# Hybrid attention layer, routed expert feed-forward and final RMS norm

A Trainium2 kernel in Tile, and a series of changes to it. Each change is traced through the code, then its result is given.

After attention and the router, the kernel keeps one row per token in `X2_d` and runs 32 expert jobs over 24 row lists of 128 rows. Five buffers `xgs` hold the lists: indirect gathers fill them, `trans_x` and `evac_x` turn them into the operands `xh` and `xl`, `gate_up` and `down` run the expert, and the list's rows are scattered to `Y_d`; the last three lists stay on chip in `kept`. `final` loads the two rows of each token from `Y_d`, adds the kept rows through one-hot matmuls in PSUM, and normalises. `tc.manual_schedule` fixes the instruction order of the PE, Pool, Activation and DVE engines, while the tile framework records every tile access, emits the semaphores and hands out slots per tag. PSUM is split into eight one-bank tiles: three `s`, two `pt`, one `pv` and two `pj`.

## The inputs

The reference program's inputs, by name, type and shape:

~~~text
x: float32 [1, 1024, 1024]
w_in: float32 [1, 1024, 3080]
b_forget: float32 [1, 8]
attn_norm: float32 [1, 1024]
out_norm_dil: float32 [1, 512]
out_norm_fox: float32 [1, 512]
w_out: float32 [1, 1024, 1024]
ffn_norm: float32 [1, 1024]
w_router_group: float32 [1, 1024, 4]
b_router_group: float32 [1, 4]
w_router_expert: float32 [1, 1024, 32]
b_router_expert: float32 [1, 32]
w_expert_gate: float32 [1, 32, 1024, 256]
w_expert_up: float32 [1, 32, 1024, 256]
w_expert_down: float32 [1, 32, 256, 1024]
rel_bias: float32 [32, 8]
final_norm: float32 [1024]
~~~

## The kernel

This version passes the check below. Parts that the changes do not touch are left out, as marked.

~~~python
import math
from contextlib import ExitStack
import numpy as np
import concourse.bass as bass
import concourse.tile as tile
from concourse import mybir
from concourse._compat import with_exitstack
from concourse.masks import make_identity
F32 = mybir.dt.float32
F32R = mybir.dt.float32r
BF = mybir.dt.bfloat16
I32 = mybir.dt.int32
AF = mybir.ActivationFunctionType
ALU = mybir.AluOpType
AX = mybir.AxisListType
PSUM = bass.MemoryType.PSUM
DRAM = bass.MemoryType.DRAM
P = 128
T = 1024
D = 1024
NT = T // P
KT = D // P
NE = 32
FE = 256
EPS = 1e-6
NEG = -1e30
BIG = 3e38
RW = 1152
RC = 288
NR = 8
FIX1 = 1
GA = 0
KS = 1
GQ = lambda nc: nc.gpsimd
NW = 0
DV = 0
HS, HQ = 1, 1
EC, PL = 1, ()
LH = 0
S1 = 1
AHD = ("r2 r3", "r4 r5", "s0 r6 r7", "r8 d6", "d0 d1", "d2 d3", "r9", "d4 d5")
LATE = ("r10",)
FIX2 = 1
XF = (0, 0, 1, 1, 0, 0, 1, 2)
FSE, FSO = 25, 25
BT = 8
ORD = ((0, 1, 2, 3), (1, 2, 3, 0))
F7 = 41
NK = 3
SP = 1
# ... lines 51 to 53 left out
AHEAD = 4
ND = 7
EV = 0
OOB = 4 * T
@with_exitstack
def hymba_layer(ctx, tc, x, w_in, b_forget, attn_norm, out_norm_dil, out_norm_fox, w_out, ffn_norm,
# ... lines 60 to 64 left out
    dram = ctx.enter_context(tc.tile_pool(name="dram", bufs=1, space=DRAM))
    const = ctx.enter_context(tc.tile_pool(name="const", bufs=1))
    bigp = ctx.enter_context(tc.tile_pool(name="bigp", bufs=4))
    ps = ctx.enter_context(tc.tile_pool(name="ps", bufs=1, space=PSUM))
    def bank(tag, bufs):
        return ps.tile([P, 512], F32, tag=tag, name=tag, bufs=bufs)
    b_s = lambda: bank("s", 3)
    b_pt = lambda: bank("pt", 2)
    b_pv = lambda: bank("pv", 1)
    b_pj = lambda: bank("pj", 2)
    R_d = dram.tile([8, RW], F32, name="R_d")
    G_d = dram.tile([8, P, RW], F32, name="G_d")
    C_d = dram.tile([8, T], F32, name="C_d")
    O_d = dram.tile([T, D], F32, name="O_d")
    XD_d = dram.tile([T, D], F32, name="XD_d")
    X2_d = dram.tile([T, D + 4], F32, name="X2_d")
    Y_d = dram.tile([2 * T, D], F32, name="Y_d")
    def bc_rows(src, n):
        return bass.AP(tensor=src.tensor, offset=src.offset, ap=[[0, P], [1, n]])
    def split(hi, lo, src, eng=None):
        ins = nc.scalar.activation(hi, src, AF.Copy)
        (eng or nc.vector).tensor_tensor(lo, src, hi, op=ALU.subtract)
        return ins
    warm = const.tile([P, 1], F32, name="warm")
    nc.vector.memset(warm, 1.0)
    nc.scalar.activation(warm, warm, AF.Sqrt)
    ident = const.tile([P, P], F32, name="ident")
    make_identity(nc, ident)
    identb = const.tile([P, P], BF, name="identb")
    nc.vector.tensor_copy(identb, ident)
    maskb = const.tile([P, P], BF, name="maskb")
    tri = const.tile([P, P], F32, name="tri")
    ones = const.tile([P, P], F32, name="ones")
    onesb = const.tile([P, P], BF, name="onesb")
    stri = const.tile([P, P], BF, name="stri")
    jp = const.tile([P, P], F32, name="jp")
# ... lines 101 to 106 left out
    zeros = const.tile([P, P], F32, name="zeros")
    nc.vector.memset(zeros, 0.0)
    ssg = const.tile([P, 2, 4, NT], F32, name="ssg")
    rso = const.tile([P, 2, NT], F32, name="rso")
    hT = [bigp.tile([P, 4, T], F32R, tag="big", name=f"hT{i}") for i in range(4)]
    hTh = lambda kt: hT[kt // 4][:, kt % 4, :]
    hTl = lambda kt: hT[2 + kt // 4][:, kt % 4, :]
    wp = ctx.enter_context(tc.tile_pool(name="wst", bufs=1))
    raw_d, want = {}, []
    queued = []
    def hold(d, ins):
        tc.add_manual_dep(d.ins, ins.name,
                          mybir.DependencyInfo(mybir.DependencyClass.Sync, mybir.DependencyReason.DATA),
                          reason="bounded DMA backlog")
    def wload(dst, src, behind=None):
        d = nc.sync.dma_start(dst, src)
        queued.append(d.ins)
        if len(queued) > AHEAD:
            hold(d, queued[-1 - AHEAD])
        if behind is not None:
            hold(d, behind)
    NRING = 9
    def expert(i):
        q, c = divmod(i, 4)
        return 2 * q + (0, 16, 17, 1)[c]
    half = lambda tag: wp.tile([P, 2, 4, FE], F32, tag=tag, name="ring", bufs=2)
    ring = []
    def load_r(n, behind=None):
        if n >= 2 * NE:
            return
        i, h = divmod(n, 2)
        e = expert(i)
        for i, w in enumerate((w_gate, w_up)):
            wload(ring[n % NRING][:, i], w[e][h * 512:(h + 1) * 512, :].rearrange("(k p) f -> p k f", p=P), behind)
    with ExitStack() as actx:
        ap = actx.enter_context(tc.tile_pool(name="attn", bufs=1))
        gain = wp.tile([P, D], F32, tag="q2", name="gain", bufs=2)
        xpair = []
        def load_x(t):
            if t % 2 == 0:
                xpair.append(wp.tile([P, 2, D], F32, tag="q1", name="xt", bufs=2))
            xt = xpair[-1][:, t % 2]
            nc.sync.dma_start(xt, x[t * P:(t + 1) * P, :])
            return xt
        def norm_in(t, xt):
            sq = ap.tile([P, D], F32, tag="on", name="sq", bufs=1)
            ss = ap.tile([P, 1], F32, tag="nm", name="ss", bufs=8)
            nc.scalar.activation(sq, xt, AF.Square, accum_out=ss)
            rs = ap.tile([P, 1], F32, tag="nm", name="rs", bufs=8)
# ... lines 156 to 158 left out
            h = ap.tile([P, D], F32, tag="prob", name="h", bufs=4)
# ... lines 160 to 167 left out
        def bias_table():
            rb = ap.tile([P, P], F32, tag="pth", name="rb", bufs=3)
# ... lines 170 to 172 left out
            at = ap.tile([4, P], F32, tag="pth", name="at", bufs=3)
            nc.gpsimd.iota(at, pattern=[[1, P]], base=0, channel_multiplier=-32, allow_small_or_imprecise_dtypes=True)
            rn = ap.tile([4, P], F32, tag="pth", name="rn", bufs=3)
            nc.vector.tensor_scalar(rn, at, 0.0, NEG, op0=ALU.is_ge, op1=ALU.mult)
            nc.vector.scalar_tensor_tensor(rn, at, 8.0, rn, op0=ALU.is_lt, op1=ALU.mult)
            oh = ap.tile([P, 3, RC], F32, tag="prob", name="oh", bufs=4)
            nc.sync.dma_start(oh, onehot[0:P])
            on = ap.tile([4, 3, RC], F32, tag="prob", name="on", bufs=4)
            nc.sync.dma_start(on, onehot[P:P + 4])
            L = wp.tile([P, 3, RC], F32, tag="q1", name="L", bufs=2)
            M = ap.tile([P, RC], F32, tag="on", name="M", bufs=1)
# ... lines 184 to 198 left out
        def load_w(c0, cn, kts=KT, k0=0, spare=False, eng=None, extra=0):
            raw = wp.tile([P, kts, cn + extra], F32, tag="wraw", name="wraw", bufs=2)
# ... lines 201 to 205 left out
            if spare:
                hi = ap.tile([P, kts, cn], F32R, tag="bias", name="whi", bufs=2)
                lo = ap.tile([P, kts, cn], F32R, tag="bias", name="wlo", bufs=2)
            else:
                hl = wp.tile([P, 2, kts, cn], F32R, tag="whl", name="whl", bufs=2)
# ... lines 211 to 213 left out
        lf = ap.tile([P, 8, NT], F32, name="lf")
        bfb = ap.tile([P, 8], F32, name="bfb")
        nc.sync.dma_start(bfb, bc_rows(b_forget, 8))
        def forget_sum():
            tmp = ap.tile([P, 8, NT], F32, name="ftmp")
# ... lines 219 to 225 left out
            lfa = ap.tile([P, 8, NT], F32, name="lfa")
# ... lines 227 to 232 left out
            nct = ap.tile([64, P], F32, tag="prob", name="nct", bufs=4)
            nc.vector.tensor_scalar(nct, bk[:64, :P], -1.0, None, op0=ALU.mult)
            nc.sync.dma_start(C_d.rearrange("h (t j) -> (h t) j", j=P), nct)
        def load_v(quad):
            c0 = (1024 if quad < 2 else 2560) + (quad % 2) * 256
            return [load_w(c0, 256, 4, k0, extra=0 if quad else 8) for k0 in (0, 4)]
# ... lines 239 to 253 left out
        def new_v():
            return ap.tile([P, NT, 4, P], F32R, tag="vq", name="vq")
        def q_cols(pair):
            fox, j = divmod(pair, 4)
            return fox * 1536 + j * P
        def proj_qk(pair, wq=None):
            qb = q_cols(pair)
            both = [wp.tile([P, 2, T], F32R, tag=n, name=n, bufs=2) for n in ("q1", "q2", "k2")]
# ... lines 262 to 285 left out
        def load_bias(pair, hd):
            fox, j = divmod(pair, 4)
            h = 2 * j + hd
            bias = ap.tile([P, T], F32, tag="bias", name="bias", bufs=2)
            if fox:
                nc.sync.dma_start(bias, bass.AP(tensor=C_d.tensor, offset=C_d.offset + h * T, ap=[[0, P], [1, T]]))
            else:
                nc.sync.dma_start(G_d[h], bass.AP(tensor=R_d.tensor, offset=R_d.offset + h * RW, ap=[[0, P], [1, RW]]))
                nc.sync.dma_start(bias, bass.AP(tensor=G_d.tensor, offset=G_d.offset + h * P * RW + 127,
                                                ap=[[RW - 1, P], [1, T]]))
            return bias
        def scores(pr, fox, qk, bias, den, hd, st):
            q1, q2, k2 = qk
            for qq in range(2):
# ... lines 300 to 302 left out
                pt_ = ap.tile([P, T], F32, tag="prob", name="prob", bufs=4)
                nm = None
                for c0, n in ([(0, 384), (384, 256)] if qi == 4 else [(c, min(512, nk - c)) for c in range(0, nk, 512)]):
# ... lines 306 to 313 left out
                    nm2 = ap.tile([P, 1], F32, tag="nm", name="nm", bufs=8)
# ... lines 315 to 324 left out
        def values(pr, vq, vh, oT, hd, st):
            def trans_q(jj, qq, tp):
                diag = jj == st
                for kk in range(2):
                    kb = 2 * jj + kk
                    if diag and kk == 1:
                        if qq == 0:
                            continue
                        o = 256
                    else:
                        o = kk * 256 + qq * P
                    nc.tensor.transpose(tp[:, o:o + P], pr[qq][:, kb * P:(kb + 1) * P], ident)
            def trans(jj, tp=None):
                diag = jj == st
                if tp is None:
                    tp = b_pt()
                    trans_q(jj, 0, tp)
                trans_q(jj, 1, tp)
                n = 384 if diag else 512
                pth = ap.tile([P, 512], F32R, tag="pth", name="pth", bufs=3)
                ptl = ap.tile([P, 512], F32R, tag="ptl", name="ptl", bufs=3)
                split(pth[:, :n], ptl[:, :n], tp[:, :n])
                return pth, ptl
# ... lines 348 to 371 left out
            ol = ap.tile([64, 256], F32, tag="ol", name="ol", bufs=2)
            nc.scalar.activation(ol, pv[64:128, :256], AF.Copy)
            nc.vector.tensor_tensor(oT[hd * 64:hd * 64 + 64, st * 256:(st + 1) * 256], pv[0:64, :256], ol, op=ALU.add)
        def finish_pair(pair, oT, den):
            rden = ap.tile([P, NT, 2], F32, tag="rden", name="rden", bufs=2)
            nc.vector.reciprocal(rden, den)
            on = ap.tile([P, NT, 2, 64], F32, tag="on", name="on", bufs=1)
# ... lines 379 to 389 left out
            for t in range(NT):
                sc = ap.tile([P, P], F32, tag="sc", name="sc", bufs=2)
# ... lines 392 to 400 left out
        def load_wo(half):
            for k in range(4):
                raw = wp.tile([P, D], F32, tag="wraw", name="woraw", bufs=2)
                r0 = (half * 4 + k) * P
                nc.sync.dma_start(raw, w_out[r0:r0 + P, :])
                hi, lo, g = wo[2 * half][:, k, :], wo[2 * half + 1][:, k, :], gO[:, half, k:k + 1]
                nc.scalar.activation(hi, raw, AF.Copy, scale=g)
                nc.vector.scalar_tensor_tensor(lo, raw, g, hi.bitcast(F32), op0=ALU.mult, op1=ALU.subtract)
        def out_dil():
            load_wo(0)
            nxt = None
            xts_ = [wp.tile([P, 2, D], F32, tag=tag, name="xtd", bufs=2) for tag in ("q2", "k2")]
            ohl = wp.tile([P, 2, 2, 512], F32R, tag="q1", name="odhl", bufs=2)
            for t in range(NT + 1):
                cur = nxt
                if t < NT:
                    rows = slice(t * P, (t + 1) * P)
                    ot = wp.tile([P, 512], F32, tag="wraw", name="otd", bufs=2)
# ... lines 419 to 465 left out
        gT = const.tile([P, KT], F32, name="gT")
        nc.sync.dma_start(gT, ffn_norm.rearrange("o (k p) -> p (o k)", p=P))
        gO = const.tile([P, 2, 4], F32, name="gO")
# ... lines 469 to 475 left out
        def run_fill(upto):
            nonlocal fdone
            while fill is not None and fdone < upto:
                fdone += 1
                next(fill, None)
        def values_of(u, pr):
            p, hd, st = u
            if st == first and hd == 0:
                oTs[p] = ap.tile([P, T], F32, tag="oT", name="oT", bufs=1)
            yield from values(pr, vqs[p // 2], (p % 2) * 2 + hd, oTs[p], hd, st)
            if st == last and hd == 1:
                finish_pair(p, oTs[p], dens[p])
        nfill, fsteps, steps = 0, 1, 0
        pend = None
        for u in units + [None]:
            sc = iter(())
            if u is not None:
                p, hd, st = u
                if hd == 0 and st == first:
                    run_fill(999)
                    dens[p] = ap.tile([P, NT, 2], F32, tag="den", name="den", bufs=2)
# ... lines 497 to 521 left out
            if u is not None and hd == 0 and st == first:
# ... lines 523 to 531 left out
                else:
                    wo = [bigp.tile([P, 4, D], F32R, tag="big", name=f"wo{i}") for i in range(4)]
                    fill, nfill, fsteps = out_dil(), 24, F7
        run_fill(999)
    mw = ctx.enter_context(tc.tile_pool(name="mw", bufs=1))
    rdp = ctx.enter_context(tc.tile_pool(name="rdp", bufs=1))
    def row(name, i):
        pool, tag = ((mw, "row"), (wp, "wraw"))[i % 2]
        return pool.tile([P, D + 4], F32, tag=tag, name=name, bufs=2)
    big_pair = lambda name: bigp.tile([P, 2, 2, 4, FE], F32, tag="big", name=name)
    big_gw = lambda name: bigp.tile([P, 2, 2, 2, 512], F32R, tag="big", name=name)
    pairA = big_pair("rpairA")
    gws = [big_gw("gw0")]
    rdx_ = bigp.tile([P, 2, 2, D], F32, tag="big", name="rdx")
# ... lines 546 to 551 left out
    def load_d(e, behind=None):
        if e % ND < 4:
            rd = rdp.tile([P, 2, D], F32, tag="rd", name="rd", bufs=4)
        else:
            rd = rdx[e % ND - 4]
        wload(rd, w_down[expert(e)].rearrange("(k p) f -> p k f", p=P), behind)
        raw_d[e] = rd
    def split_quarter(raw, m, eng=None):
        w, q = gws[m // 2 % 2][:, m % 2], m % 2
        src = raw[:, :, 2 * q:2 * q + 2, :].rearrange("p i k f -> p k i f")
        hi, lo = (w[:, i].rearrange("p k (i f) -> p k i f", f=FE) for i in range(2))
        split(hi, lo, src, eng)
    def split_half(n, eng=None, load=True):
        if n < 2 * NE:
            for q in range(2):
                split_quarter(ring[n % NRING], 2 * n + q, (nc.gpsimd, None)[q] if eng == 'mix' else eng)
            if n and load:
                want.append(n + NRING)
                while len(want) > (LAG if n >= LAG0 else 0):
                    load_r(want.pop(0))
    def gather(xg, src_ix):
        return nc.gpsimd.indirect_dma_start(out=xg, out_offset=None, in_=X2_d[:, :],
                                     in_offset=bass.IndirectOffsetOnAxis(ap=src_ix, axis=0),
                                     bounds_check=T - 1, oob_is_err=False)
    def trans_x(xg):
        tps = []
        for g in range(2):
            tp = b_pt()
            for j in range(4):
                kt = 4 * g + j
                nc.tensor.transpose(tp[:, j * P:(j + 1) * P], xg[:, kt * P:(kt + 1) * P], ident)
            tps.append(tp)
        return tps
    def evac_x(tp, j, g):
        side = j % 3 == 1
        xt = [x_[g][:, :, 0::3] if side else x_[g][:, :, 1:3] for x_ in (xh, xl)]
        src = lambda k: tp[:, k * P:(k + 1) * P].rearrange("p (b c) -> p b c", b=2)
        for k in range(4):
            nc.scalar.activation(xt[0][:, k], src(k), AF.Copy, scale=gT[:, 4 * g + k:4 * g + k + 1])
        for k in range(4):
            nc.vector.scalar_tensor_tensor(xt[1][:, k], src(k), gT[:, 4 * g + k:4 * g + k + 1], xt[0][:, k].bitcast(F32),
                                           op0=ALU.mult, op1=ALU.subtract)
    def after(*ins):
        st = ExitStack()
        for i in ins:
            st.enter_context(tc.issue_after(i))
        return st
    dstM = const.tile([P, 3, 8], I32, name="dstM")
    srcM = const.tile([P, 3, 8], I32, name="srcM")
    srcF = const.tile([P, 3, 2], I32, name="srcF")
    eqA = const.tile([P, 2, 8], F32, name="eqA")
    L = mw.tile([P, NT, 40], F32, name="Lg")
    mx = mw.tile([P, NT, 2, 8], F32, name="mx")
    with tc.tile_pool(name="p4", bufs=1) as p4:
        rraw = rdp.tile([P, KT, 40], F32, tag="rd", name="rraw", bufs=4)
# ... lines 607 to 610 left out
        wr = p4.tile([P, KT, 80], F32R, name="wr")
# ... lines 612 to 616 left out
        br = p4.tile([P, 40], F32, name="br")
# ... lines 618 to 620 left out
        io = const.tile([P, P], F32, name="io")
        nc.gpsimd.iota(io, pattern=[[1, P]], base=0, channel_multiplier=0, allow_small_or_imprecise_dtypes=True)
        dst1 = p4.tile([P, NT, 2], F32, name="dst1")
        nc.gpsimd.iota(dst1, pattern=[[2 * P, NT], [1, 2]], base=-OOB, channel_multiplier=2,
                       allow_small_or_imprecise_dtypes=True)
        table = b_pv()
        acc = const.tile([P, NT + 1, NE], BF, name="acc")
        nc.vector.memset(acc[:, 0, :], 0.0)
        sgn = p4.tile([P, NE], F32, name="sgn")
        nc.vector.memset(sgn, 1.0)
        for down_ in (slice(1, 16, 2), slice(16, 32, 2)):
            nc.vector.memset(acc[0:1, 0, down_], 1.0 - P)
            nc.vector.memset(sgn[:, down_], -1.0)
        tm = p4.tile([P, 2, 8], F32, name="tm")
        nc.vector.memset(tm, 0.0)
        E_k = const.tile([P, NT, 2], F32, name="E_k")
        POS = const.tile([P, NT, 2], F32, name="POS")
        VALS = const.tile([P, NT, 2, 2], F32R, name="VALS")
        rs2 = p4.tile([P, NT], F32, name="rs2")
        rms2 = p4.tile([P, NT], F32, name="rms2")
        def load_o(g):
            ot = rdp.tile([P, 4, 512], F32, tag="rd", name="ot", bufs=4)
            nc.sync.dma_start(ot, O_d[g * 512:(g + 1) * 512, 512:].rearrange("(t p) c -> p t c", p=P))
            return [ot[:, t] for t in range(4)]
        def norm_o(t, ot):
            nc.scalar.activation(ot, ot, AF.Copy, scale=rso[:, 1, t:t + 1])
            oh_ = p4.tile([P, 512], F32R, tag="oTh", name="oTh", bufs=2)
            ol_ = p4.tile([P, 512], F32R, tag="oTl", name="oTl", bufs=2)
            tp = b_pt()
            for j in range(4):
                nc.tensor.transpose(tp[:, j * P:(j + 1) * P], ot[:, j * P:(j + 1) * P], ident)
            split(oh_, ol_, tp)
            return oh_, ol_
        def load_xd(t):
            xt = row("x4", t)
            nc.sync.dma_start(xt[:, 0:D], XD_d[t * P:(t + 1) * P, :])
            return xt
        hi_done = {}
        def out_proj(t, o, x2):
            rows = slice(t * P, (t + 1) * P)
            oh_, ol_ = o
            ss = p4.tile([P, 2], F32, tag="ss", name="ss", bufs=2)
# ... lines 663 to 686 left out
        def router(t, x2):
            hs = []
            for g in range(2):
# ... lines 690 to 693 left out
                hx = p4.tile([P, 4, 2, P], F32R, tag="h2", name="h2", bufs=2)
# ... lines 695 to 703 left out
            ls = p4.tile([80, 256], F32, tag="ls", name="ls", bufs=1)
# ... lines 705 to 711 left out
        V = nc.vector
        V.tensor_copy(VALS, dst1[:, :, :, None].to_broadcast([P, NT, 2, 2]))
        meta = p4.tile([P, NT, 4], F32, name="meta")
        V.memset(meta, 0.0)
        def gates():
            Q = GQ(nc)
            tl = lambda shape, name: p4.tile([P] + shape, F32, name=name)
# ... lines 719 to 739 left out
        def route(t):
            tl = lambda shape, name, dt=F32: p4.tile([P] + shape, dt, tag=name, name=name, bufs=1 if name in ("pm", "Os", "sel4") else 2)
# ... lines 742 to 759 left out
            O = tl([2, NE], "Ohot")
# ... lines 761 to 777 left out
            for k in range(2):
                po = p4.tile([P, P], F32R, tag=f"po{k}", name=f"po{k}", bufs=1)
# ... lines 780 to 834 left out
        with after(tab_done.ins):
            for _ in range(NW):
                nc.tensor.matmul(b_pj()[:, 0:NT * 40], ident, L.rearrange("p t e -> p (t e)"), start=True, stop=True)
        tab = table[:, 0:NE].rearrange("p (b q o) -> p b o q", b=2, o=2)
        LO, HI, ALL = slice(0, 64), slice(64, P), slice(0, P)
        V.tensor_scalar(eqA, tab[:, 0], 0.0, None, op0=ALU.is_equal)
        V.tensor_tensor(tm[HI, 0], eqA[HI, 0], tab[LO, 1, 0], op=ALU.mult)
        V.tensor_tensor(tm[LO, 1], eqA[LO, 1], tab[HI, 1, 1], op=ALU.mult)
        V.scalar_tensor_tensor(dstM[:, 0:2], tm, float(OOB), tab[:, 0], op0=ALU.add, op1=ALU.add)
        for h in range(2):
            rows = (HI, LO)[h]
            V.tensor_scalar(dstM[rows, 2], tab[rows, 1, h], float(OOB), None, op0=ALU.add)
        V.tensor_scalar(srcM, dstM, 1, None, op0=ALU.logical_shift_right)
        idx_ready = V.tensor_scalar(srcF, srcM[:, :, 0:2], T - 1, None, op0=ALU.min)
        if S1:
            with after(idx_ready.ins, e2_done):
                split_half(1, None, False)
    def load_y():
        yys = []
        for i in range(NT // 2):
            yy = bigp.tile([P, 2, 2, D], F32, tag="big", name="fy")
            for k in range(2):
                t = 2 * i + k
                nc.sync.dma_start(yy[:, k], Y_d[2 * t * P:2 * (t + 1) * P, :].rearrange("(p k) c -> p k c", k=2))
                yys.append(yy[:, k])
        return yys
    early = {}
    def combine_kept(t, bks, ks):
        for n, bk in enumerate(bks):
            for i in ks:
                for q in range(2):
                    nc.tensor.matmul(bk, hots[i // 2][:, i % 2, t], kept[i][:, q, n * 512:(n + 1) * 512],
                                     start=(i + q == 0), stop=(i == NK - 1 and q == 1))
    def final(combine):
        yys = load_y()
        for yy in yys:
            nc.gpsimd.tensor_tensor(yy[:, 0, :], yy[:, 0, :], yy[:, 1, :], op=ALU.add)
        def finish_out(t):
            o, ss = yys[t][:, 0, :], sss[t]
            nc.vector.reciprocal(ss, ss)
            halves = [slice(0, D)] if t < NT - 1 else [slice(0, 512), slice(512, D)]
            for c in halves:
                (nc.gpsimd if t in PL and combine else nc.vector).scalar_tensor_tensor(
                    o[:, c], o[:, c], ss, gain_l[:, c], op0=ALU.mult, op1=ALU.mult)
                nc.sync.dma_start(out[t * P:(t + 1) * P, c], o[:, c])
        sss = []
        for t, yy in enumerate(yys):
            o = yy[:, 0, :]
            if combine:
                bks = early.pop(t, None)
                ks = range(NK - 2 if bks else 0, NK)
                if bks is None:
                    bks = [(b_pj, b_s, b_pt)[t % 3]() for _ in range(2)]
                combine_kept(t, bks, ks)
                for n, bk in enumerate(bks):
                    c = slice(n * 512, (n + 1) * 512)
                    nc.vector.tensor_tensor(o[:, c], o[:, c], bk, op=ALU.add)
            if t:
                finish_out(t - 1)
            ss = mo.tile([P, 1], F32, tag="fss", name="fss", bufs=3)
            if t < NT - 1:
                nc.scalar.activation(yy[:, 1, :], o, AF.Square, accum_out=ss)
            else:
                s2 = [mo.tile([P, 1], F32, tag="gate", name="fs2", bufs=2) for _ in range(2)]
                for n in range(2):
                    c = slice(n * 512, (n + 1) * 512)
                    nc.scalar.activation(yy[:, 1, c], o[:, c], AF.Square, accum_out=s2[n])
                nc.vector.tensor_tensor(ss, s2[0], s2[1], op=ALU.add)
            nc.scalar.activation(ss, ss, AF.Sqrt, scale=1.0 / D, bias=epsT)
            sss.append(ss)
        finish_out(NT - 1)
    mo = ctx.enter_context(tc.tile_pool(name="mo", bufs=1))
    xh, xl = ([mo.tile([P, 4, 4, 64], F32R, name=f"{n}{g}") for g in range(2)] for n in ("xh", "xl"))
    def gate_up(gu, c0, h):
        for k in range(4):
            kt = 4 * h + k
            wh, wl = (gws[h][:, k // 2, i, k % 2] for i in range(2))
            ah, al = (a[h][:, k].rearrange("p b c -> p (b c)")[:, c0:c0 + P] for a in (xh, xl))
            nc.tensor.matmul(gu, ah, wh, start=(kt == 0), stop=False)
            nc.tensor.matmul(gu, ah, wl, start=False, stop=False)
            nc.tensor.matmul(gu, al, wh, start=False, stop=(kt == KT - 1))
    def gate_cols(parts):
        gs = mo.tile([P, 2], F32, tag="gate", name="gate", bufs=2)
        for to, xg, rows, first, mask in parts:
            g = gs[to]
            nc.scalar.activation(g[:, 0:1], xg[rows, D:D + 1], AF.Copy, scale=1.0 if mask is None else mask[rows])
            nc.vector.tensor_scalar(g[:, 1:2], xg[rows, D + 2:D + 3], first[rows], xg[rows, D + 1:D + 2],
                                    op0=ALU.mult, op1=ALU.add)
        return gs
    def act_mul(gu, gs):
        sg = mo.tile([P, FE], F32, tag="sg", name="sg", bufs=1)
        nc.scalar.activation(sg, gu[:, 0:256], AF.Silu, scale=gs[:, 0:1])
        nc.vector.scalar_tensor_tensor(sg, sg, gs[:, 1:2], gu[:, 256:512], op0=ALU.mult, op1=ALU.mult)
        return sg
    def trans_h(hm):
        tp = b_pv()
        for j in range(2):
            nc.tensor.transpose(tp[:, j * P:(j + 1) * P], hm[:, j * P:(j + 1) * P], ident)
        ht = mo.tile([P, 256], F32, tag="ht", name="ht", bufs=1)
        nc.scalar.activation(ht, tp[:, :256], AF.Copy)
        return ht
    def down(ht, rd, parts):
        bks = []
        for n in range(2):
            bks.append(b_s())
            for j in range(2):
                nc.tensor.matmul(bks[n], ht[:, j * P:(j + 1) * P], rd[:, j, n * 512:(n + 1) * 512],
                                 start=(j == 0), stop=(j == 1))
        for of, xg, rows, w in parts:
            for n in range(2):
                y = xg[rows, n * 512:(n + 1) * 512]
                if w is None:
                    nc.vector.tensor_tensor(y, y, bks[n][of], op=ALU.add)
                else:
                    nc.vector.scalar_tensor_tensor(y, y, w[rows], bks[n][of], op0=ALU.mult, op1=ALU.add)
    def scatter(y, dst_ix):
        return nc.gpsimd.indirect_dma_start(out=Y_d[:, :], out_offset=bass.IndirectOffsetOnAxis(ap=dst_ix, axis=0),
                                     in_=y, in_offset=None, bounds_check=2 * T - 1, oob_is_err=False)
    def overflow_list():
        cb = b_pj()
        nc.tensor.matmul(cb[:NE, 0:NO], acc[:, NT, :], onesb[:, 0:NO], start=True, stop=False)
        nc.tensor.matmul(cb[:NE, 0:NO], acc[:, 0, :], nob, start=False, stop=True)
        nc.tensor.matmul(cb[:NE, NO:2 * NO], acc[:, 0, :], nob, start=True, stop=True)
        yield None
        lim = mo.tile([NE, 7], F32, name="lim")
        nc.gpsimd.iota(lim, pattern=[[P, 7]], base=P, channel_multiplier=0, allow_small_or_imprecise_dtypes=True)
        more = mo.tile([NE, 7], F32, name="more")
        nc.vector.tensor_tensor(more, cb[:NE, 0:7], lim, op=ALU.is_gt)
        ov = mo.tile([NE, 1], F32, name="ov")
        nc.vector.tensor_reduce(ov, more, axis=AX.X, op=ALU.add)
        desc = mo.tile([NE, 1], F32, name="desc")
        nc.vector.tensor_scalar(desc, cb[:NE, NO:NO + 1], 0.0, None, op0=ALU.is_gt)
        cm = mo.tile([NE, NO], BF, name="cm")
# ... lines 968 to 970 left out
        shb = mo.tile([NE, NE], BF, name="shb")
        nc.vector.scalar_tensor_tensor(shb, jp[:NE, :NE], 0.0, sh, op0=ALU.is_equal, op1=ALU.add)
        yield None
        pc = b_pj()
        nc.tensor.matmul(pc[:NE, 0:NO], shb, cm, start=True, stop=True)
        yield None
        conf = mo.tile([NE, 1], F32, name="conf")
        nc.vector.tensor_scalar(conf, pc[:NE, 0:1], 1.5 * P, None, op0=ALU.is_gt)
        nc.vector.tensor_tensor(ov, ov, conf, op=ALU.add)
        ovb = mo.tile([NE, NO], BF, name="ovb")
        nc.vector.tensor_copy(ovb, ov.to_broadcast([NE, NO]))
        yield None
        sb_ = b_pj()
        nc.tensor.matmul(sb_[:NE, 0:NO], stri[:NE, :NE], ovb, start=True, stop=True)
        yield None
        stt = mo.tile([NE, 1], F32, name="stt")
        nc.vector.tensor_copy(stt, sb_[:NE, 0:1])
        en = mo.tile([NE, 1], F32, name="en")
# ... lines 989 to 991 left out
        ind = mo.tile([NE, NO], BF, name="ind")
        nc.vector.scalar_tensor_tensor(ind, io[:NE, 0:NO], en, i1, op0=ALU.is_lt, op1=ALU.mult)
        vals = mo.tile([NE, 4, P], BF, tag="ht", name="vals", bufs=1)
# ... lines 995 to 1006 left out
        nov = mo.tile([P, 1], F32, name="nov")
        nc.vector.tensor_reduce(nov, lst[:, 2, :], axis=AX.X, op=ALU.add)
        novi = mo.tile([P, 1], I32, name="novi")
        nc.vector.tensor_copy(novi, nov)
        rr = mo.tile([P, 1], F32, name="rr")
        nc.vector.memset(rr, 0.0)
        over.extend((lst, novi, rr))
    RI = (0, 2, 1)
    gsrc = lambda j: (srcF if j < 5 else srcM)[:, RI[j % 3], j // 3:j // 3 + 1]
    hts = {}
    xgs = [row(f"xg{i}", i) for i in range(4)] + [mo.tile([P, D + 4], F32, name="xg4")]
    NX = len(xgs)
    gd = [gather(xgs[j], gsrc(j)) for j in range(NX)]
    for i, op in enumerate(LATE):
        (load_r if op[0] == "r" else load_d)(int(op[1:]), gd[GA].ins if i >= LH else None)
    for g, tp in enumerate(trans_x(xgs[0])):
        evac_x(tp, 0, g)
    par = mo.tile([P, 3, 8], I32, name="par")
    nc.vector.tensor_scalar(par, dstM, 1, None, op0=ALU.bitwise_and)
    firstM = mo.tile([P, 3, 8], F32, name="firstM")
    nc.vector.tensor_scalar(firstM, par, 0, None, op0=ALU.is_equal)
    mkA = mo.tile([P, 2, 8], F32, name="mkA")
    nc.vector.tensor_scalar(mkA, eqA, -1.0, 1.0, op0=ALU.mult, op1=ALU.add)
    fA1 = mo.tile([P, 8], F32, name="fA1")
    nc.vector.tensor_copy(fA1, firstM[:, 1])
    nc.vector.memset(fA1[0:64], 1.0)
    epsT = mo.tile([P, 1], F32, name="epsT")
    nc.vector.memset(epsT, EPS)
    tok0 = mo.tile([P, NT], F32, name="tok0")
    nc.gpsimd.iota(tok0, pattern=[[P, NT]], base=0, channel_multiplier=0, allow_small_or_imprecise_dtypes=True)
    srcL = mo.tile([P, NK], F32, name="srcL")
    rel = mo.tile([P, NK, NT], F32, name="rel")
    kept, hots, over = [], [], []
    NO = 24
    nob = mo.tile([P, NO], BF, name="nob")
    nc.vector.memset(nob, -1.0)
    hms = {}
    ET = mybir.EngineType
    with tc.manual_schedule(engines={ET.PE, ET.Pool, ET.Activation, ET.DVE}):
        def job(i):
            q, c = divmod(i, 4)
            x0, xq, x1 = (xgs[(3 * q + k) % NX] for k in range(3))
            f0, f1, fq = (firstM[:, k, q:q + 1] for k in range(3))
            m0, m1 = (mkA[:, k, q:q + 1] for k in range(2))
            e0, e1 = (eqA[:, k, q:q + 1] for k in range(2))
            return ((((ALL, x0, ALL, f0, m0),), ((ALL, x0, ALL, f0),), 64),
                    (((LO, x0, HI, f0, e0), (HI, xq, HI, fq, None)), ((LO, x0, HI, None), (HI, xq, HI, fq)), 128),
                    (((LO, xq, LO, fq, None), (HI, x1, LO, f1, e1)), ((LO, xq, LO, fq), (HI, x1, LO, f1)), 0),
                    (((ALL, x1, ALL, f1, m1),), ((ALL, x1, ALL, fA1[:, q:q + 1]),), 64))[c]
        def finish(i, ht):
            q, c = divmod(i, 4)
            j = 3 * q + c - 1
            if c and 0 < j < 3 * 8 - 4:
                gather(xgs[(j + 4) % NX], gsrc(j + 4))
            down(ht, raw_d.pop(i), job(i)[1])
            if c:
                y = xgs[j % NX][:, 0:D]
                if j < 3 * 7:
                    sc = scatter(y, dstM[:, RI[c - 1], q:q + 1])
                    if j >= 3 * 7 - HS:
                        hold(sc, queued[-HQ])
                else:
                    if i == NE - 2:
                        hts[0] = trans_h(hms.pop(NE - 1))
                    yk = wp.tile([P, 2, D], F32R, tag=("q1", "k2", "q1")[c - 1], name="yk", bufs=2)
                    for n in range(2):
                        cc = slice(n * 512, (n + 1) * 512)
                        split(yk[:, 0, cc], yk[:, 1, cc], y[:, cc])
                    kept.append(yk)
            if i + ND < NE:
                load_d(i + ND)
        def token_onehot(i):
            if i % 2 == 0:
                hots.append(wp.tile([P, 2, NT, P], F32R, tag=("k2", "q2")[i // 2], name="oh", bufs=2))
            nc.vector.tensor_tensor(hots[i // 2][:, i % 2], io[:, None, :].to_broadcast([P, NT, P]),
                                    rel[:, i, :, None].to_broadcast([P, NT, P]), op=ALU.is_equal)
        for e in range(NE):
            if e == 20:
                ol_steps = overflow_list()
                for k in range(NK):
                    nc.vector.tensor_copy(srcL[:, k:k + 1], srcM[:, RI[k], 7:8])
                nc.vector.tensor_tensor(rel, srcL[:, :, None].to_broadcast([P, NK, NT]),
                                        tok0[:, None, :].to_broadcast([P, NK, NT]), op=ALU.subtract)
            gu = b_pj()
            cols, _, c0 = job(e)
            gs = gate_cols(cols)
            gate_up(gu, c0, 0)
            split_half(2 * e + 2)
            if e == NE - 1:
                finish(e - 2, ht)
            if e:
                ht = trans_h(hms.pop(e - 1))
            tps = None
            if e % 4 != 2 and e + 1 < NE:
                j = 3 * ((e + 1) // 4) + (e + 1) % 4
                tps = trans_x(xgs[j % NX])
                evac_x(tps[0], j, 0)
            if e in OL0:
                next(ol_steps, None)
            gate_up(gu, c0, 1)
            if tps and EV == 0:
                evac_x(tps[1], j, 1)
            hms[e] = act_mul(gu, gs)
            if tps and EV == 1:
                evac_x(tps[1], j, 1)
            if SP == 0:
# ... lines 1113 to 1115 left out
            if 0 < e < NE - 2:
                finish(e - 1, ht)
            if tps and EV == 2:
                evac_x(tps[1], j, 1)
            if NE - 1 - NK <= e < NE - 1:
                token_onehot(e - (NE - 1 - NK))
            if SP == 1:
                split_half(2 * e + 3)
        finish(NE - 2, ht)
        for t in range(EC):
            early[t] = [b_pt(), b_pt()]
            combine_kept(t, early[t], range(NK - 2))
        finish(NE - 1, hts[0])
        gain_l = rdp.tile([P, D], F32, tag="rd", name="gain_l", bufs=4)
        with after(queued[-1]):
            nc.sync.dma_start(gain_l, bc_rows(final_norm, D))
        final(True)
    lst, novi, rr = over
    n_over = nc.values_load(novi[0:1, 0:1], min_val=0, max_val=NO)
    with tc.For_i(0, n_over, 1):
        for i in range(NK):
            y = xgs[i % 4][:, 0:D]
            nc.vector.tensor_tensor(y, kept[i][:, 0].bitcast(F32), kept[i][:, 1].bitcast(F32), op=ALU.add)
            scatter(y, dstM[:, RI[i], 7:8])
        o16 = tri[:, 0:NO]
# ... lines 1141 to 1143 left out
        es = mo.tile([P, 5], F32, name="es")
        nc.vector.tensor_reduce(es, s16, axis=AX.X, op=ALU.add)
        off = mo.tile([P, 1], F32, name="off")
# ... lines 1147 to 1149 left out
        ei = mo.tile([P, 1], I32, name="ei")
# ... lines 1151 to 1153 left out
        for h in range(2):
            r = half("q2")
            for i, w in enumerate((w_gate, w_up)):
                nc.sync.dma_start(r[:, i], w[bass.ds(e_reg, 1), h * 512:(h + 1) * 512, :]
                                  .rearrange("o (k p) f -> p (o k) f", p=P))
            for q in range(2):
                split_quarter(r, 2 * h + q)
        ovd = rdp.tile([P, 2, D], F32, tag="rd", name="ovd", bufs=4)
        nc.sync.dma_start(ovd, w_down[bass.ds(e_reg, 1)].rearrange("o (k p) f -> p (o k) f", p=P))
        pq = tri[:, 32:48].rearrange("p (t k) -> p t k", k=2)
        pc = mo.tile([P, 2], F32, name="pc")
# ... lines 1165 to 1170 left out
        nc.vector.scalar_tensor_tensor(pq, eq, -1e6, pq, op0=ALU.mult, op1=ALU.add)
        tb2 = b_pj()
        for g in range(2):
            po = rdp.tile([P, 8, P], F32R, tag="rd", name="po2", bufs=4)
# ... lines 1175 to 1177 left out
            for i in range(8):
                nc.tensor.matmul(tb2[:, 0:2], po[:, i], VALS[:, g * 4 + i // 2, i % 2, :],
                                 start=(g + i == 0), stop=(g == 1 and i == 7))
        t2 = mo.tile([P, 1], F32, name="t2")
        nc.vector.tensor_copy(t2, tb2[:, 0:1])
        d2 = mo.tile([P, 1], I32, name="d2")
        nc.vector.tensor_scalar(d2, t2, float(OOB), None, op0=ALU.add)
        c2 = mo.tile([P, 1], I32, name="c2")
        c2b = mo.tile([P, 1], I32, name="c2b")
        nc.vector.tensor_scalar(c2, d2, 1, None, op0=ALU.logical_shift_right)
        f2 = mo.tile([P, 1], F32, name="f2")
        nc.vector.tensor_scalar(c2b, d2, 1, None, op0=ALU.bitwise_and)
        nc.vector.tensor_scalar(f2, c2b, 0, None, op0=ALU.is_equal)
        gather(xgs[0], c2)
        for g, tp in enumerate(trans_x(xgs[0])):
            evac_x(tp, 0, g)
        gu = b_pj()
        for h in range(2):
            gate_up(gu, 64, h)
        gs = gate_cols(((slice(0, P), xgs[0], slice(0, P), f2, None),))
        down(trans_h(act_mul(gu, gs)), ovd, ((slice(0, P), xgs[0], slice(0, P), f2),))
        scatter(xgs[0][:, 0:D], d2)
        nc.vector.tensor_scalar(rr, rr, 1.0, None, op0=ALU.add)
        final(False)
def _bias_onehot():
    u = np.arange(RW)
    delta = T - 1 - u
    oh = np.zeros((33, 3, RW), np.float32)
    for b, dil in enumerate((1, 4, 16)):
        valid = (delta >= 0) & (delta % dil == 0) & (delta // dil <= 128)
        dist = np.clip(delta, 0, None)
        d32 = np.maximum(dist, 1).astype(np.float32)
        large = 16 + (np.log(d32 / np.float32(16)) / np.float32(math.log(2048 / 16)) * np.float32(16)).astype(np.int32)
        bucket = np.where(dist < 16, dist, np.minimum(large, 31))
        for i in range(RW):
            oh[bucket[i] if valid[i] else 32, b, i] = 1.0
    oh = oh.reshape(33, 3, RW // RC, RC).transpose(2, 0, 1, 3)
    return np.ascontiguousarray(np.concatenate([oh[:, :32].reshape(128, 3, RC), oh[:, 32]]))
_INS = ["x", "w_in", "b_forget", "attn_norm", "out_norm_dil", "out_norm_fox", "w_out", "ffn_norm",
        "w_router_group", "b_router_group", "w_router_expert", "b_router_expert",
        "w_expert_gate", "w_expert_up", "w_expert_down", "rel_bias", "final_norm"]
def kernel(**inputs):
# ... lines 1220 to 1223 left out
    for name in _INS:
        a = np.ascontiguousarray(inputs[name])
        arrays[f"in_{name}"] = a
        args.append(nc.dram_tensor(f"in_{name}", a.shape, mybir.dt.from_np(a.dtype), kind="ExternalInput").ap())
    oh = _bias_onehot()
    arrays["bias_onehot"] = oh
    args.append(nc.dram_tensor("bias_onehot", oh.shape, F32, kind="ExternalInput").ap())
    args.append(nc.dram_tensor("out_0", (1, T, D), F32, kind="ExternalOutput").ap())
    with tile.TileContext(nc) as tc:
        hymba_layer(tc, *args)
    r = run_bass_kernel_spmd(nc, [arrays], core_ids=[0])
    return r.results[0]["out_0"]
~~~

## The check

Each version is built for the chip and then run in the instruction-level simulator with its race detector on. The run must end, and the outputs must be finite and agree with the reference within bounds. A version can fail by a data race (a PSUM bank conflict among them), a semaphore race, a deadlock, NaN or inf, wrong values, a read of memory that it has not written, or a refusal by the build. The simulator fills memory that was never written with NaN and refuses most reads of bytes that still belong to an earlier tile. Tile gives a tile its slot at its first write; tiles of one tag take their slots in the order in which the code first writes them, while other ready work may be reordered; a deadlock over slots is found when the kernel is built.

## Change 1, to the kernel above

~~~diff
--- before.py
+++ after.py
@@ -35,7 +35,7 @@
 NW = 0
 DV = 0
 HS, HQ = 1, 1
-EC, PL = 1, ()
+EC, PL = 2, ()
 LH = 0
 S1 = 1
 AHD = ("r2 r3", "r4 r5", "s0 r6 r7", "r8 d6", "d0 d1", "d2 d3", "r9", "d4 d5")
@@ -864,11 +864,18 @@
             for i in ks:
                 for q in range(2):
                     nc.tensor.matmul(bk, hots[i // 2][:, i % 2, t], kept[i][:, q, n * 512:(n + 1) * 512],
-                                     start=(i + q == 0), stop=(i == NK - 1 and q == 1))
-    def final(combine):
-        yys = load_y()
-        for yy in yys:
-            nc.gpsimd.tensor_tensor(yy[:, 0, :], yy[:, 0, :], yy[:, 1, :], op=ALU.add)
+                                     start=False, stop=(i == NK - 1 and q == 1), skip_group_check=True)
+    def second_rows(t, yy):
+        bks = [(b_pt, b_pj, b_s)[t % 3]() for _ in range(2)]
+        for n, bk in enumerate(bks):
+            if t == 0:
+                nc.tensor.matmul(bk, hots[0][:, 0, t], kept[0][:, 0, n * 512:(n + 1) * 512], start=True, stop=True)
+            nc.scalar.activation(bk, yy[:, 1, n * 512:(n + 1) * 512], AF.Copy)
+        return bks
+    def final(yys, combine):
+        if not combine:
+            for yy in yys:
+                nc.gpsimd.tensor_tensor(yy[:, 0, :], yy[:, 0, :], yy[:, 1, :], op=ALU.add)
         def finish_out(t):
             o, ss = yys[t][:, 0, :], sss[t]
             nc.vector.reciprocal(ss, ss)
@@ -934,19 +941,17 @@
         nc.scalar.activation(ht, tp[:, :256], AF.Copy)
         return ht
     def down(ht, rd, parts):
-        bks = []
         for n in range(2):
-            bks.append(b_s())
+            c = slice(n * 512, (n + 1) * 512)
+            bk = b_s()
             for j in range(2):
-                nc.tensor.matmul(bks[n], ht[:, j * P:(j + 1) * P], rd[:, j, n * 512:(n + 1) * 512],
-                                 start=(j == 0), stop=(j == 1))
-        for of, xg, rows, w in parts:
-            for n in range(2):
-                y = xg[rows, n * 512:(n + 1) * 512]
+                nc.tensor.matmul(bk, ht[:, j * P:(j + 1) * P], rd[:, j, c], start=(j == 0), stop=(j == 1))
+            for of, xg, rows, w in parts:
+                y = xg[rows, c]
                 if w is None:
-                    nc.vector.tensor_tensor(y, y, bks[n][of], op=ALU.add)
+                    nc.vector.tensor_tensor(y, y, bk[of], op=ALU.add)
                 else:
-                    nc.vector.scalar_tensor_tensor(y, y, w[rows], bks[n][of], op0=ALU.mult, op1=ALU.add)
+                    nc.vector.scalar_tensor_tensor(y, y, w[rows], bk[of], op0=ALU.mult, op1=ALU.add)
     def scatter(y, dst_ix):
         return nc.gpsimd.indirect_dma_start(out=Y_d[:, :], out_offset=bass.IndirectOffsetOnAxis(ap=dst_ix, axis=0),
                                      in_=y, in_offset=None, bounds_check=2 * T - 1, oob_is_err=False)
@@ -1055,11 +1060,9 @@
                     (((ALL, x1, ALL, f1, m1),), ((ALL, x1, ALL, fA1[:, q:q + 1]),), 64))[c]
         def finish(i, ht):
             q, c = divmod(i, 4)
-            j = 3 * q + c - 1
-            if c and 0 < j < 3 * 8 - 4:
-                gather(xgs[(j + 4) % NX], gsrc(j + 4))
             down(ht, raw_d.pop(i), job(i)[1])
             if c:
+                j = 3 * q + c - 1
                 y = xgs[j % NX][:, 0:D]
                 if j < 3 * 7:
                     sc = scatter(y, dstM[:, RI[c - 1], q:q + 1])
@@ -1073,6 +1076,8 @@
                         cc = slice(n * 512, (n + 1) * 512)
                         split(yk[:, 0, cc], yk[:, 1, cc], y[:, cc])
                     kept.append(yk)
+                if 0 < j < 3 * 8 - 4:
+                    gather(xgs[(j + 4) % NX], gsrc(j + 4))
             if i + ND < NE:
                 load_d(i + ND)
         def token_onehot(i):
@@ -1122,14 +1127,17 @@
             if SP == 1:
                 split_half(2 * e + 3)
         finish(NE - 2, ht)
+        yys = load_y()
         for t in range(EC):
-            early[t] = [b_pt(), b_pt()]
-            combine_kept(t, early[t], range(NK - 2))
+            early[t] = second_rows(t, yys[t])
+            combine_kept(t, early[t], (0,))
         finish(NE - 1, hts[0])
+        for t in range(EC):
+            combine_kept(t, early[t], (1,))
         gain_l = rdp.tile([P, D], F32, tag="rd", name="gain_l", bufs=4)
         with after(queued[-1]):
             nc.sync.dma_start(gain_l, bc_rows(final_norm, D))
-        final(True)
+        final(yys, True)
     lst, novi, rr = over
     n_over = nc.values_load(novi[0:1, 0:1], min_val=0, max_val=NO)
     with tc.For_i(0, n_over, 1):
@@ -1198,7 +1206,7 @@
         down(trans_h(act_mul(gu, gs)), ovd, ((slice(0, P), xgs[0], slice(0, P), f2),))
         scatter(xgs[0][:, 0:D], d2)
         nc.vector.tensor_scalar(rr, rr, 1.0, None, op0=ALU.add)
-        final(False)
+        final(load_y(), False)
 def _bias_onehot():
     u = np.arange(RW)
     delta = T - 1 - u
~~~

The change seeds PSUM banks with second rows through `second_rows`, accumulates kept matmuls onto them, raises `EC`, splits `down` by halves and moves the `gather` in `finish`. Two things are to be checked: whether `final(yys, True)` adds each tile's `yy[:, 1, :]` and each `kept` product exactly once, and whether every bank that `combine_kept` adds into holds defined data and set written-bits.

In `final(yys, True)` the Pool additions stand under `if not combine:`, so `yy[:, 1, :]` enters a sum only through `second_rows`, which runs for t = 0 and 1. Tiles 2 to 7 lose it. For t = 0 and 1 the early calls add `(0,)` and `(1,)`, and `range(NK - 2 if bks else 0, NK)` is 1, 2, so `kept[1]` is added twice. Both faults spoil values, which are compared only after the run.

`early[0]` holds both `pt` slots, each given a 512-column `start=True` matmul and an activation seed; `early[1]` holds two `pj` banks. At t = 2 `early.pop(t, None)` returns None, and `(b_pj, b_s, b_pt)[t % 3]` makes two new `pt` tiles in the slots that `early[0]` used. No line seeds them. Their first matmul has `start=False`, and the bits are still set, so by the Trainium skill's PSUM page it adds to the bytes already there. Those bytes belong to `early[0]`, and the simulator refuses that read during the run, before any comparison.

Verdict: it reads memory that it has not written, or goes out of bounds.

Result: the version read memory that it had not written, or went out of bounds.

~~~text
RuntimeError: Attempt to read data for psum tensor pt_10491 (id: 790) accessed memory that's potentially conflicting with
  - pt_10421 (line 70, id: 784)
~~~

## Change 2, to the kernel above

~~~diff
--- before.py
+++ after.py
@@ -1055,11 +1055,9 @@
                     (((ALL, x1, ALL, f1, m1),), ((ALL, x1, ALL, fA1[:, q:q + 1]),), 64))[c]
         def finish(i, ht):
             q, c = divmod(i, 4)
-            j = 3 * q + c - 1
-            if c and 0 < j < 3 * 8 - 4:
-                gather(xgs[(j + 4) % NX], gsrc(j + 4))
             down(ht, raw_d.pop(i), job(i)[1])
             if c:
+                j = 3 * q + c - 1
                 y = xgs[j % NX][:, 0:D]
                 if j < 3 * 7:
                     sc = scatter(y, dstM[:, RI[c - 1], q:q + 1])
@@ -1073,6 +1071,8 @@
                         cc = slice(n * 512, (n + 1) * 512)
                         split(yk[:, 0, cc], yk[:, 1, cc], y[:, cc])
                     kept.append(yk)
+                if 0 < j < 3 * 8 - 4:
+                    gather(xgs[(j + 4) % NX], gsrc(j + 4))
             if i + ND < NE:
                 load_d(i + ND)
         def token_onehot(i):
~~~

The change moves the `gather` for list `j + 4` in `finish` from before `down` to after the scatter or the kept split of list `j`. Two things are to be checked: whether `xgs[(j + 4) % NX]` is filled before `trans_x` and `gate_cols` read it, and whether its earlier scatter has finished reading that buffer when the gather writes it.

`NX` is 5, and `gd` fills lists 0 to 4. The guard `0 < j < 3 * 8 - 4` passes j = 1 to 19, so `finish` gathers lists 5 to 23, each once. With `q, c = divmod(i, 4)`, `finish(i, ht)` for these j runs in iteration e = 4q + c + 1. List j + 4 is transposed at e = 4q + c + 3 for c = 1 or 2 and at e = 4q + 7 for c = 3, and `gate_cols` reads it one iteration after that. The gather stands two or three iterations ahead of its first reader, and the tracked read after write makes the reader wait.

(j + 4) % 5 equals (j - 1) % 5, so the gather overwrites the buffer of list j - 1. That list's scatter was written in an earlier `finish` call. The Trainium skill's DMA page says that sharing a queue does not order two DMAs; the recorded write after read does, through the scatter's completion semaphore. The scatter of list j, now in front on Pool, reads a different buffer and waits for `down` and other code that precedes it. No wait points forward.

Verdict: it passes the check.

Result: the version passed the check.

## Change 3, on top of change 2

~~~diff
--- before.py
+++ after.py
@@ -934,19 +934,17 @@
         nc.scalar.activation(ht, tp[:, :256], AF.Copy)
         return ht
     def down(ht, rd, parts):
-        bks = []
         for n in range(2):
-            bks.append(b_s())
+            c = slice(n * 512, (n + 1) * 512)
+            bk = b_s()
             for j in range(2):
-                nc.tensor.matmul(bks[n], ht[:, j * P:(j + 1) * P], rd[:, j, n * 512:(n + 1) * 512],
-                                 start=(j == 0), stop=(j == 1))
-        for of, xg, rows, w in parts:
-            for n in range(2):
-                y = xg[rows, n * 512:(n + 1) * 512]
+                nc.tensor.matmul(bk, ht[:, j * P:(j + 1) * P], rd[:, j, c], start=(j == 0), stop=(j == 1))
+            for of, xg, rows, w in parts:
+                y = xg[rows, c]
                 if w is None:
-                    nc.vector.tensor_tensor(y, y, bks[n][of], op=ALU.add)
+                    nc.vector.tensor_tensor(y, y, bk[of], op=ALU.add)
                 else:
-                    nc.vector.scalar_tensor_tensor(y, y, w[rows], bks[n][of], op0=ALU.mult, op1=ALU.add)
+                    nc.vector.scalar_tensor_tensor(y, y, w[rows], bk[of], op0=ALU.mult, op1=ALU.add)
     def scatter(y, dst_ix):
         return nc.gpsimd.indirect_dma_start(out=Y_d[:, :], out_offset=bass.IndirectOffsetOnAxis(ap=dst_ix, axis=0),
                                      in_=y, in_offset=None, bounds_check=2 * T - 1, oob_is_err=False)
~~~

The change makes `down` work one 512-column half at a time, so that each bank's matmuls are followed at once by the vector updates that read it. Two things are to be checked: whether every row and column of `y` in `parts` is scaled and added exactly once, and whether the three `b_s` slots rotate without a wait that the fixed engine order cannot satisfy.

`job` gives `parts` one or two entries. The old loops took each entry with n = 0 and 1; the new ones take n = 0 and 1 with each entry, so the same two or four vector instructions are written, each on `y = xg[rows, c]`. In a two-entry job the entries name different tiles, such as `x0` rows 64 to 127 and `xq` rows 64 to 127, and the two halves are columns 0 to 511 and 512 to 1023. No two instructions share an element, so the order is free, and every element is scaled by `w` or only added to once.

Each `b_s` tile is one bank of 512 columns, written by two matmuls with `start=(j == 0)`. All vector reads of it now stand before the next `b_s()` is first written, so in code order one `s` tile is open at a time against three slots. A matmul that reuses a slot waits for vector updates earlier in the code, and those wait for matmuls earlier on PE. Every wait points backwards, so the rotation closes no circle.

Verdict: it passes the check.

Result: the version passed the check.

## Change 4, on top of change 3

~~~diff
--- before.py
+++ after.py
@@ -1053,9 +1053,11 @@
                     (((ALL, x1, ALL, f1, m1),), ((ALL, x1, ALL, fA1[:, q:q + 1]),), 64))[c]
         def finish(i, ht):
             q, c = divmod(i, 4)
+            j = 3 * q + c - 1
+            if c and 0 < j < 3 * 8 - 4:
+                gather(xgs[(j + 4) % NX], gsrc(j + 4))
             down(ht, raw_d.pop(i), job(i)[1])
             if c:
-                j = 3 * q + c - 1
                 y = xgs[j % NX][:, 0:D]
                 if j < 3 * 7:
                     sc = scatter(y, dstM[:, RI[c - 1], q:q + 1])
@@ -1069,8 +1071,6 @@
                         cc = slice(n * 512, (n + 1) * 512)
                         split(yk[:, 0, cc], yk[:, 1, cc], y[:, cc])
                     kept.append(yk)
-                if 0 < j < 3 * 8 - 4:
-                    gather(xgs[(j + 4) % NX], gsrc(j + 4))
             if i + ND < NE:
                 load_d(i + ND)
         def token_onehot(i):
~~~

The change moves the `gather` for list `j + 4` in `finish` back to before `down` and computes `j` ahead of the `if c:` block. Two things are to be checked: whether `xgs[(j + 4) % NX]` has no pending reader, the scatter of list `j - 1` included, when the gather writes it, and whether `j` and its guard select the same lists as before for every `c`.

(j + 4) % 5 equals (j - 1) % 5, so the gather at the head of `finish(i, ht)` writes the buffer of list j - 1. For c = 2 or 3 the scatter of that list was written in `finish(i - 1)`; for c = 1 it was written in `finish(i - 2)`. The `down` of the current job touches list j and, for c = 1 or 2, list j + 1; `gate_cols` and `trans_x` in this iteration reach no list beyond j + 2. Lists j to j + 2 lie in other buffers. The last reader left is the scatter of list j - 1, and the recorded write after read makes the gather wait for its completion count.

`j = 3 * q + c - 1` is now computed for c = 0 too, for example j = 2 at i = 4. The test `c and 0 < j < 3 * 8 - 4` stops at c = 0, and the later uses of `j` stand under `if c:`. For c = 1 to 3 the range gives j = 1 to 19, so lists 5 to 23 are gathered once each, two or three iterations ahead of `trans_x`.

Verdict: it passes the check.

Result: the version passed the check.

## Change 5, on top of change 3

~~~diff
--- before.py
+++ after.py
@@ -35,7 +35,7 @@
 NW = 0
 DV = 0
 HS, HQ = 1, 1
-EC, PL = 1, ()
+EC, PL = 2, ()
 LH = 0
 S1 = 1
 AHD = ("r2 r3", "r4 r5", "s0 r6 r7", "r8 d6", "d0 d1", "d2 d3", "r9", "d4 d5")
@@ -864,11 +864,16 @@
             for i in ks:
                 for q in range(2):
                     nc.tensor.matmul(bk, hots[i // 2][:, i % 2, t], kept[i][:, q, n * 512:(n + 1) * 512],
-                                     start=(i + q == 0), stop=(i == NK - 1 and q == 1))
-    def final(combine):
-        yys = load_y()
-        for yy in yys:
-            nc.gpsimd.tensor_tensor(yy[:, 0, :], yy[:, 0, :], yy[:, 1, :], op=ALU.add)
+                                     start=False, stop=(i == NK - 1 and q == 1), skip_group_check=True)
+    def second_rows(t, yy):
+        bks = [(b_pt, b_pj, b_s)[t % 3]() for _ in range(2)]
+        for n, bk in enumerate(bks):
+            nc.scalar.activation(bk, yy[:, 1, n * 512:(n + 1) * 512], AF.Copy)
+        return bks
+    def final(yys, combine):
+        if not combine:
+            for yy in yys:
+                nc.gpsimd.tensor_tensor(yy[:, 0, :], yy[:, 0, :], yy[:, 1, :], op=ALU.add)
         def finish_out(t):
             o, ss = yys[t][:, 0, :], sss[t]
             nc.vector.reciprocal(ss, ss)
@@ -881,12 +886,10 @@
         for t, yy in enumerate(yys):
             o = yy[:, 0, :]
             if combine:
-                bks = early.pop(t, None)
-                ks = range(NK - 2 if bks else 0, NK)
-                if bks is None:
-                    bks = [(b_pj, b_s, b_pt)[t % 3]() for _ in range(2)]
-                combine_kept(t, bks, ks)
-                for n, bk in enumerate(bks):
+                combine_kept(t, early[t], range(NK - 1 if t < EC else 0, NK))
+                if t + 2 < NT:
+                    early[t + 2] = second_rows(t + 2, yys[t + 2])
+                for n, bk in enumerate(early.pop(t)):
                     c = slice(n * 512, (n + 1) * 512)
                     nc.vector.tensor_tensor(o[:, c], o[:, c], bk, op=ALU.add)
             if t:
@@ -1120,14 +1123,17 @@
             if SP == 1:
                 split_half(2 * e + 3)
         finish(NE - 2, ht)
+        yys = load_y()
         for t in range(EC):
-            early[t] = [b_pt(), b_pt()]
-            combine_kept(t, early[t], range(NK - 2))
+            early[t] = second_rows(t, yys[t])
+            combine_kept(t, early[t], (0,))
         finish(NE - 1, hts[0])
+        for t in range(EC):
+            combine_kept(t, early[t], (1,))
         gain_l = rdp.tile([P, D], F32, tag="rd", name="gain_l", bufs=4)
         with after(queued[-1]):
             nc.sync.dma_start(gain_l, bc_rows(final_norm, D))
-        final(True)
+        final(yys, True)
     lst, novi, rr = over
     n_over = nc.values_load(novi[0:1, 0:1], min_val=0, max_val=NO)
     with tc.For_i(0, n_over, 1):
@@ -1196,7 +1202,7 @@
         down(trans_h(act_mul(gu, gs)), ovd, ((slice(0, P), xgs[0], slice(0, P), f2),))
         scatter(xgs[0][:, 0:D], d2)
         nc.vector.tensor_scalar(rr, rr, 1.0, None, op0=ALU.add)
-        final(False)
+        final(load_y(), False)
 def _bias_onehot():
     u = np.arange(RW)
     delta = T - 1 - u
~~~

The change copies the second rows of `yys` into PSUM by scalar activation alone, accumulates the kept matmuls onto them with `start=False`, and loads `yys` earlier. Two things are to be checked: whether the slots of `pt`, `pj` and `s` can be allocated two tiles ahead in the fixed engine order, and whether earlier matmuls or transposes left every column's written-bit set in each seeded bank.

`second_rows` takes two banks from `(b_pt, b_pj, b_s)[t % 3]`. In `final`, tile t + 2 has the tag of tile t - 1, whose banks the vector adds read one iteration earlier. Each tag therefore has two free slots when the activation first writes, and no wait points forward.

`trans_x` at e = 29 is the last user of both `pt` slots before `early[0]`. It writes four transposes per bank, each overwriting 128 columns. The Trainium skill's PSUM page states that a starting write clears the bits of the whole 2 KiB bank and sets only its own columns, and that ScalarE writes leave the bits alone. After the fourth transpose only columns 384 to 511 have their bit set, and the activation seed does not change that.

The first `kept[0]` matmul has `start=False`. In columns 0 to 383 it finds the bit clear and overwrites the seed; the later ones add to that. For tokens 0 to 127 the second row is lost in output columns 0 to 383 and 512 to 895, and the outputs disagree with the reference.

Verdict: it gives wrong values.

Result: the version gave wrong values.

~~~text
output 0 (1, 1024, 1024): relative error 7.343e-02 (under 2e-2 is asked for); farthest at (0, 88, 636): -3.328624963760376 for 1.877751350402832
~~~

## Change 6, on top of change 3

~~~diff
--- before.py
+++ after.py
@@ -35,7 +35,7 @@
 NW = 0
 DV = 0
 HS, HQ = 1, 1
-EC, PL = 1, ()
+EC, PL = 2, ()
 LH = 0
 S1 = 1
 AHD = ("r2 r3", "r4 r5", "s0 r6 r7", "r8 d6", "d0 d1", "d2 d3", "r9", "d4 d5")
~~~

The change raises `EC` from 1 to 2, so that two output tiles start their kept accumulation before the last `finish`. Two things are to be checked: whether the `pt` slots suffice for every `early` bank written before `final` releases any, and whether `early[1]` receives each `kept` product exactly once across the early and final calls of `combine_kept`.

`b_pt` has two slots. `early[0] = [b_pt(), b_pt()]` takes both when `combine_kept(0, early[0], range(NK - 2))` writes them with i = 0. With `EC` at 2 the loop goes on to t = 1, and the first matmul of `combine_kept(1, ...)` needs a third `pt` slot.

The two held tiles are released by their last readers, the vector adds `o[:, c]` plus `bk` in `final` at t = 0. Those adds wait for `combine_kept(0, bks, ks)` with `ks` = 1, 2, which is eight more matmuls into the same two banks. They stand behind the t = 1 matmul on PE, and `tc.manual_schedule` lists PE, so its order cannot change. The t = 1 matmul waits for a slot, the slot waits for the vector add, the add waits for the t = 0 matmuls, and these wait behind the t = 1 matmul. The circle is closed when the kernel is built.

As for the products, `early[1]` is meant to get i = 0 early and i = 1, 2 in `final`, each once. The arithmetic is right, but the build never gets past the slot.

Verdict: it deadlocks.

Result: the version deadlocked.

~~~text
DeadlockException: Deadlock detected!
Tile pt_10415 (needed by I-10417, InstMatmult from kernel.py::866) is waiting for a slot of tag 'pt' (without tag= or offset=, a tile's tag is its name) of pool 'ps' (bufs=2); all of that tag's slots are held by pt_10409, pt_10410.
If the tiles on a line above must be live at the same time, raise bufs= for their tag or give some of them another tag.
  line 1230, in kernel: with tile.TileContext(nc) as tc:
~~~

## Change 7, on top of change 3

~~~diff
--- before.py
+++ after.py
@@ -1053,9 +1053,11 @@
                     (((ALL, x1, ALL, f1, m1),), ((ALL, x1, ALL, fA1[:, q:q + 1]),), 64))[c]
         def finish(i, ht):
             q, c = divmod(i, 4)
+            j = 3 * q + c - 1
+            if c and 0 < j < 3 * 8 - 4:
+                gather(xgs[(j + 4) % NX], gsrc(j + 4))
             down(ht, raw_d.pop(i), job(i)[1])
             if c:
-                j = 3 * q + c - 1
                 y = xgs[j % NX][:, 0:D]
                 if j < 3 * 7:
                     sc = scatter(y, dstM[:, RI[c - 1], q:q + 1])
~~~

The change issues the `gather` for list `j + 4` before `down` in `finish` and keeps the existing one after the scatter or kept split, so both run. Two things are to be checked: whether nothing modifies `xgs[(j + 4) % NX]` between the two gathers, and whether both writes are ordered after that buffer's earlier scatter and before its readers `trans_x` and `gate_cols`.

For j = 1 to 19 both gathers write `xgs[(j + 4) % NX]`, which is the buffer of list j - 1. Between them stand `down` and the scatter of list j; the kept branch needs j of 21 or more, where the guard is false. `down` updates list j and, for c = 1 or 2, list j + 1, and the scatter reads list j. With five buffers none of these is the gathered one. `X2_d` and `srcM` are not written in the loop either, so the second gather brings the same rows from the same indices, and rows whose index is out of bounds are left alone by both.

The first gather follows the scatter of list j - 1, written one or two `finish` calls earlier, and the recorded write after read makes it wait for that scatter to complete. The second is a recorded write after write and waits for the first. `trans_x` reads the buffer two or three iterations later and `gate_cols` after that; both wait for the second gather. Pool waits only on earlier work, so nothing blocks.

Verdict: it passes the check.

Result: the version passed the check.
